# A change to a kernel

A Trainium2 kernel in raw Bass. Each change is traced through the code before it is run; then its result is given, and at the end why.

## The inputs

From the reference program:

~~~python
D_MODEL = 1024
BATCH = 1
SEQ = 512
DEPTH = 1
N_MEM = 256
CONV_CH = D_MODEL
CONV_WIDTH = 31
N_HEADS = 8
HEAD_DIM = D_MODEL // N_HEADS
ATTN_W = N_HEADS * HEAD_DIM
IDX_HEADS = 8
IDX_DIM = 64
TOPK_MAX = 256
Q_BLOCK = 128
X_HEADS = 4
X_HEAD_DIM = 128
X_W = X_HEADS * X_HEAD_DIM
D_FF = 4 * D_MODEL
EPS = 1e-6
IN_SIZES = (CONV_CH, CONV_CH, ATTN_W, ATTN_W, ATTN_W, IDX_HEADS * IDX_DIM, IDX_DIM, IDX_HEADS, D_MODEL, D_MODEL)
IN_WIDTH = sum(IN_SIZES)
ML_HEADS = 4
ML_QK = 64
ML_V = 128
ML_CONV = 4
ML_CHUNK = 64
MLA_HEADS = 8
MLA_NOPE = 64
MLA_ROPE = 32
MLA_V = 64
MLA_Q_RANK = 256
MLA_KV_RANK = 128
ROPE_THETA = 10000.0
D_FF_2 = 4 * D_MODEL
ML_WIDTH = ML_HEADS * ML_V
MLA_WIDTH = MLA_HEADS * MLA_V
MIX_WIDTH = ML_WIDTH + MLA_WIDTH
QK_COLS = 2 * ML_HEADS * ML_QK
GATE_COLS = 2 * ML_HEADS
IN_WIDTH_2 = QK_COLS + 2 * ML_WIDTH + GATE_COLS + MLA_Q_RANK + MLA_KV_RANK + MLA_ROPE
_drawn_inputs = setup_inputs
def setup_inputs(seed=0):
    out = dict(first_inputs(seed))
    for name, value in second_inputs(seed + 1).items():
        if name != "x":
            out[name + "_2"] = value
    return out
def setup_inputs(seed=0):
    import zlib
    import numpy as np
    out = dict(_drawn_inputs(seed))
    spreads = {}
    factors = {'norm_mix_g': 3.359,
     'b_gate': 8.0,
     'conv_ln_g': 5.128,
     'conv_ln_b': 5.342,
     'norm_x_g': 8.0,
     'norm_mem_g': 8.0,
     'conv_b_2': 15.195,
     'q_norm_2': 7.379,
     'kv_norm_2': 2.695,
     'norm_ffn_g': 4.187,
     'ml_head_norm_2': 7.511}
    for name, (base, spread) in spreads.items():
        noise = np.random.default_rng([zlib.crc32(name.encode()), seed]).standard_normal(out[name].shape)
        drawn = base * np.exp(spread * noise) if base else spread * noise
        out[name] = jnp.asarray(drawn.astype(out[name].dtype))
    for name, factor in factors.items():
        out[name] = (out[name] * factor).astype(out[name].dtype)
    return out
~~~

## The kernel

This version passes the check below. Parts that the changes do not touch are left out, as marked.

~~~python
from contextlib import ExitStack
import numpy as np
import concourse.bass as bass
from concourse import mybir
ALU = mybir.AluOpType
ACT = mybir.ActivationFunctionType
AX = mybir.AxisListType
F32 = mybir.dt.float32
F32R = mybir.dt.float32r
I32 = mybir.dt.int32
P = 128
D = 1024
KB = D // P
T = 512
TB = T // P
M = 256
MB = M // P
EPS = 1e-6
TAPS = 31
# ... lines 20 to 24 left out
XH = 4
# ... lines 26 to 29 left out
MLA_HEADS = 8
NOPE = 64
ROPE = 32
MLA_V = 64
# ... lines 34 to 39 stand in the diff
TAKEN_BELOW = -3.2e38
STAGES = [("MK", 4), ("MV", 4), ("QI", 4), ("KI", 1), ("C", 16), ("G", 16), ("V", 8), ("ATT", 16),
          ("CO", 8), ("AO", 8), ("MX", 8), ("QX", 4), ("OX", 4), ("FF1", 64), ("CQ", 2), ("CKV", 1),
          ("KR", 1), ("QK", 4), ("VM", 4), ("OM", 4), ("UQ", 2), ("UKV", 1), ("WO", 8), ("FF2", 64)]
CH = {}
_n = 0
for _name, _count in STAGES:
    CH[_name] = _n
    _n += _count
CHUNKS = _n
OUTS = [("MK", 4), ("MV", 2), ("QI", 4), ("KI", 1), ("C", 16), ("G", 16), ("V", 8), ("ATT", 16),
        ("CO", 8), ("AO", 8), ("MX", 8), ("QX", 4), ("OX", 8), ("FF1", 64), ("CQ", 2), ("CKV", 1),
        ("KR", 1), ("QK", 4), ("VM", 4), ("OM", 4), ("UQ", 8), ("UKV", 8), ("WO", 8), ("FF2", 64)]
O = {}
_n = 0
for _name, _count in OUTS:
    O[_name] = _n
    _n += _count
DVE_FROM = O["CO"]
# ... lines 59 to 69 left out
CONSTS = [("ident", P), ("ones", P), ("bias", T), ("maskT", P), ("misc", 8)]
# ... lines 71 to 87 left out
ln_sum logits_ready mean2 mem_added mem_scaled mem_squared mix_added mix_hi mix_ready ml_conv ml_decay
ml_den ml_diag ml_floor ml_gated ml_hi ml_inv ml_mrow ml_num ml_out ml_ready ml_root ml_rows ml_s ml_sT
ml_scale ml_spread ml_sq ml_sum ml_var norm2 o_gated o_hi o_ready ox_first pT_copied pT_ready p_inv
p_ready p_scaled pad_zeroed post_added post_first post_scaled post_summed pv_done q_moved q_roped qi_split qk_pad
# ... lines 92 to 98 stand in the diff
ML_END = ML_EVERY * (ML_HEADS - 1) - ML_LEAD + 13
LN_MEAN_AT, LN_VAR_AT, LN_SCALE_AT, LN_SILU_AT, LN_SPLIT_AT = 4, 9, 12, 16, 17
MEM_SCALE_AT = 26
def program(nc, stream, xT, memT, cols_in, consts_in, sel_in, pos_in, out):
    with ExitStack() as ctx:
# ... lines 104 to 123 left out
        values = at("values", [P, TB, D], H0)
# ... lines 125 to 127 left out
        ssq = at("ssq", [P, T], QK0 + 2048)
        sq = at("sq", [P, 2, T], QK0 + 4096)
        bias = at("bias", [P, TB, T], BIAS0)
        kxT = at("kxT", [P, XH, M], KX0)
        vx = at("vx", [P, MB, XH * P], KX0 + 4096)
# ... lines 133 to 198 left out
        mixed = at("mixed", [P, KB, T], C0)
# ... lines 200 to 206 left out
        ones = con("ones", P)
        eps = con("misc", 1, EPS_COL)
        ps = [ctx.enter_context(nc.psum_tensor(f"bank{i}", [P, 512], F32)) for i in range(8)]
        STAT = 4
# ... lines 211 to 213 left out
        chunk_done = sem("chunk_done")
        evac_act = sem("evac_act")
        evac_dve = sem("evac_dve")
# ... lines 217 to 221 left out
        sems = {n: sem(n) for n in SEMAPHORES.split()}
# ... lines 223 to 248 left out
        def _(sp):
# ... lines 250 to 254 left out
            with sp.Fori(1, CHUNKS // RING) as i:
                for j in range(RING):
                    sp.wait_ge(chunk_done, RING * i + j - (RING - 1))
# ... lines 258 to 260 left out
            for i in range(KB):
                if i in POOL_ADDS:
                    sp.wait_ge(sems["y_pool"], POOL_ADDS.index(i) + 1)
                else:
                    sp.wait_ge(sems["y_written"], len([j for j in range(i + 1) if j not in POOL_ADDS]))
# ... lines 266 to 268 left out
        def _(pool):
# ... lines 270 to 274 left out
            last = CH["FF2"] // RING
# ... lines 276 to 282 left out
            for j in range(KB):
                nc.gpsimd.tensor_tensor(res[:, j, :], res[:, j, :], col("norm_final_g", j).to_broadcast([P, T]),
                                        ALU.mult).then_inc(sems["x2_gained"], 1)
            for j in range(KB):
                pool.wait_ge(sems["x2_gained"], j + 1)
                nc.gpsimd.tensor_tensor(res[:, j, :], res[:, j, :], rstd[:, :], ALU.mult).then_inc(sems["x2_done"], 1)
# ... lines 289 to 298 left out
            for j in range(1, KB):
                pool.wait_ge(sems["post_scaled"], j + 1)
                pool.wait_ge(sems["x2_done"], KB)
# ... lines 302 to 307 left out
            for j in POOL_ADDS:
                pool.wait_ge(sems["y_scaled"], j + 1)
                nc.gpsimd.tensor_tensor(y_out[:, j, :], ffy[:, j, :], res[:, j, :], ALU.add
                                        ).then_inc(sems["y_pool"], 1)
        @block.tensor
        def _(pe):
            def mm(o, l, r, start=True, stop=True):
                return nc.tensor.matmul(o, l, r, start=start, stop=stop)
            def three(o, wh, wl, xh, xl, start, stop):
                mm(o, wh, xh, start, False)
                mm(o, wh, xl, False, False)
                return mm(o, wl, xh, False, stop)
            def bank_free(o, first=None):
                if (o if first is None else first) >= DVE_FROM + RING:
                    pe.wait_ge(evac_dve, o - RING + 1 - DVE_FROM)
                elif first is not None or RING <= o <= DVE_FROM:
                    pe.wait_ge(evac_act, o - RING + 1)
            def chunk(c, slot, o, bank, hi, lo, width=T, ready=None, base=0, first=None, ks=range(KB)):
                if ks[0] == 0:
                    pe.wait_ge(w_lo_done, c + 1)
                    if o is not None:
                        bank_free(o, first)
                for k in ks:
                    if ready is not None:
                        pe.wait_ge(ready, base + k + 1)
                    m = three(ps[bank][:, 0:width], w_slot(w_hi, slot, k), w_slot(w_lo, slot, k),
                              hi[:, k, 0:width], lo[:, k, 0:width], k == 0, k == KB - 1)
                if ks[-1] == KB - 1:
                    m.then_inc(chunk_done, 1)
            def stage(name, n, hi, lo, width=T, ready=None, base=0):
                c0, o0 = CH[name], O[name]
                if n <= RING:
                    for j in range(n):
                        chunk(c0 + j, (c0 + j) % RING, o0 + j, (o0 + j) % RING, hi, lo, width,
                              ready if j == 0 else None, base)
                    return
                with pe.Fori(0, n // RING) as i:
                    for j in range(RING):
                        chunk(RING * i + c0 + j, (c0 + j) % RING, RING * i + (o0 + j), (o0 + j) % RING,
                              hi, lo, width, ready if j == 0 else None, base, first=o0 + j)
            def token_major(c0, o0, blocks, hi, lo, ready=None, base=0, beside=None):
                for t in range(RING):
                    slot = (c0 + t) % RING
                    if beside is not None:
                        beside(t)
                    pe.wait_ge(w_lo_done, c0 + t + 1)
                    for b in range(blocks):
                        if t == 0:
                            bank_free(o0 + b)
                        for kk in range(2):
                            k = 2 * t + kk
                            if ready is not None and b == 0:
                                pe.wait_ge(ready, base + k + 1)
                            o = ps[(o0 + b) % RING][:, :]
                            xh, xl = hi[:, k, b * P:(b + 1) * P], lo[:, k, b * P:(b + 1) * P]
                            wh, wl = w_slot(w_hi, slot, kk, T), w_slot(w_lo, slot, kk, T)
# ... lines 364 to 369 stand in the diff
                    if s is not None:
# ... lines 371 to 381 stand in the diff
                    for tb in range(TB):
                        m = mm(ps[5][:, tb * P:(tb + 1) * P], ones, spread[:, tb, :])
                    m.then_inc(sems["scales_ready"], 1)
            def attend(G0, n_heads, score, value, hook=None):
# ... lines 386 to 391 left out
                def turn(n):
# ... lines 393 to 396 left out
                    for kb in range(keys_of(G, qb) // P):
                        r = slice(kb * P, (kb + 1) * P)
                        m = nc.tensor.transpose(ps[6 + U % 2][:, r], probs[:, U % 2, r], ident)
                    m.then_inc(sems["pT_ready"], 1)
                def values_out(n):
# ... lines 402 to 406 left out
                    for kb in range(nk):
                        m = mm(out_of(G)[0][:, qb * P:(qb + 1) * P], value(G, kb),
# ... lines 409 to 412 left out
                for n in range(n_units):
                    if n + 2 < n_units:
                        scores(n + 2)
                    if hook is not None:
# ... lines 417 to 424 left out
            token_major(CH["MV"], O["MV"], MB, mem_hi, mem_lo,
                        beside=lambda t: token_scales((sems["squares_added"], KB - 1), x_sq[:, 0, :], 1, t - 1))
# ... lines 427 to 430 left out
            mm(ps[4][:, 0:M], ones, mem_sq[:, 0, :])
            for b in range(MB):
# ... lines 433 to 440 left out
            m.then_inc(sems["wi_turned"], 1)
            for n in range(3 * IDX_HEADS):
# ... lines 443 to 446 left out
                o, keys, b = ps[6 + n % 2][:, 0:(qb + 1) * P], slice(0, (qb + 1) * P), slice(qb * P, (qb + 1) * P)
# ... lines 448 to 450 left out
                mm(o, qi_parts[:, h, b], ki_hi[:, keys], True, False)
                mm(o, qi_parts[r, h, b], ki_lo[r, keys], False, True).then_inc(sems["logits_ready"], 1)
            stage("C", 16, a_hi, a_lo)
            stage("G", 16, a_hi, a_lo)
            for half in range(2):
                token_major(CH["V"] + 4 * half, O["V"] + 4 * half, TB, a_hi, a_lo)
# ... lines 457 to 461 left out
            def conv_out_chunk(j, ks=range(KB)):
                c = CH["CO"] + j
                if ks[0] == 0 and j < 2:
                    pe.wait_ge(evac_act, DVE_FROM)
                elif ks[0] == 0:
                    pe.wait_ge(evac_dve, j - 1)
                chunk(c, c % RING, None, j % 2, b_hi, b_lo, ready=sems["convact_ready"] if j == 0 else None, ks=ks)
            def dsa_score(G, qb, o):
                pe.wait_ge(evac_act, O["ATT"] + 2 * G + 2)
                return mm(o, qT[:, G % 2, qb * P:(qb + 1) * P], kT[:, G % 2, 0:(qb + 1) * P])
            def dsa_hook(n):
# ... lines 473 to 479 left out
                if n in (LN_MEAN_AT, LN_VAR_AT):
                    pe.wait_ge(sems["ln_added"], (KB - 1) * (1 if n == LN_MEAN_AT else 2))
                    mm(ps[3][:, :], ones, ln_rstd[:, :]).then_inc(sems["ln_sum"], 1)
# ... lines 483 to 485 left out
            attend(DSA_G, HEADS, dsa_score,
                   lambda G, kb: values[:, kb, G * P:(G + 1) * P], dsa_hook)
# ... lines 488 to 490 left out
            pe.wait_ge(evac_dve, KB)
            stage("AO", KB, c_hi, c_lo, ready=sems["o_ready"])
            stage("MX", KB, a_hi, a_lo, ready=sems["mix_ready"])
            def xq_chunk(h, ks=range(KB)):
                if ks[0] == 0:
                    last = O["QX"] + (h - RING if h < XH - 1 else 0)
                    pe.wait_ge(evac_dve, last + 1 - DVE_FROM)
# ... lines 498 to 509 stand in the diff
                if h == 0 and qb < 2:
                    pe.wait_ge(sems["stat_root"], 3)
                return mm(o, qxT[:, h, qb * P:(qb + 1) * P], kxT[:, h, :])
            attend(X_G, XH, x_score, lambda G, kb: vx[:, kb, (G - X_G) * P:(G - X_G + 1) * P], x_hook)
            for j in range(XH):
                c = CH["OX"] + j
                pe.wait_ge(w_lo_done, c + 1)
                for r in range(2):
                    o = O["OX"] + 2 * j + r
                    bank_free(o)
                    for k in range(XH):
                        if j == 0 and r == 0:
                            pe.wait_ge(sems["o_ready"], X_G + k + 1)
                        m = three(ps[o % RING][:, :], w_slot(w_hi, c % RING, r * XH + k),
                                  w_slot(w_lo, c % RING, r * XH + k), xo_hi[:, k, :], xo_lo[:, k, :],
                                  k == 0, k == XH - 1)
                    if r == 0:
                        m.then_inc(sems["ox_first"], 1)
                m.then_inc(chunk_done, 1)
# ... lines 529 to 542 left out
            def norm_ffn(k):
                if k == KB - 1:
                    stat(3, STAT, [(sems["ssq_added"], 2 * KB, ssq[:, :])])
            feed_forward("FF1", 0, 1, norm_ffn)
            stage("CQ", 2, a_hi, a_lo, ready=sems["hg_ready"], base=2 * KB)
            stat(4, STAT, [(sems["ssq_added"], 3 * KB, ssq[:, :])])
# ... lines 549 to 552 left out
            for tb in range(TB):
                m = nc.tensor.transpose(ps[6][:, tb * P:(tb + 1) * P], ssq[:, tb * P:(tb + 1) * P], ident)
            m.then_inc(sems["rt_turned"], 1)
            stage("QK", 4, a_hi, a_lo)
            stat(6, STAT, [(sems["cq_squared"], k + 1, cq_sq[:, k, :]) for k in range(2)])
# ... lines 558 to 560 left out
            for t in range(2):
                c = CH["UQ"] + t
                pe.wait_ge(w_lo_done, c + 1)
                for j in range(4):
# ... lines 565 to 572 left out
                    if j < 3:
                        m.then_inc(sems["uq_out"], 1)
                m.then_inc(chunk_done, 1)
# ... lines 576 to 584 left out
            for j in range(TB):
# ... lines 586 to 590 left out
                m.then_inc(chunk_done if j == TB - 1 else sems["kv_values_done"], 1)
# ... lines 592 to 598 left out
            pe.wait_ge(evac_dve, O["WO"] - DVE_FROM)
# ... lines 600 to 604 left out
            def ml_step(h, st):
# ... lines 606 to 619 left out
                if 4 <= st < 4 + TB:
# ... lines 621 to 626 left out
                    part = sT[:, u % 2, 0:T - jb * P]
                    mm(num[:, jb * P:T], v_ml[:, jb, h * ML_V:(h + 1) * ML_V], part, jb == 0, jb == TB - 1)
                    for qb in range(jb, TB):
                        m = mm(dn[:, qb:qb + 1], part[:, (qb - jb) * P:(qb - jb + 1) * P], ones[:, 0:1],
                               jb == 0 and qb == 0, jb == TB - 1)
                    m.then_inc(sems["ml_out"], 1)
                if st == 8:
                    pe.wait_ge(sems["ml_sq"], h + 1)
                    pe.wait_ge(sems["ml_den"], h + 1)
                    for tb in range(TB):
                        m = mm(dn[:, TB + tb:TB + tb + 1], ml_square[:, tb * P:(tb + 1) * P], ones[:, 0:1])
                    m.then_inc(sems["ml_sum"], 1)
                if st == 10:
                    pe.wait_ge(sems["ml_spread"], h + 1)
                    for tb in range(TB):
                        m = mm(dn[:, tb * P:(tb + 1) * P], ones, ml_spread[:, tb, :])
# ... lines 643 to 646 left out
            def mla_score(G, qb, o):
# ... lines 648 to 651 left out
                return mm(o, qh[0:NOPE + ROPE, h, qb * P:(qb + 1) * P], kh[0:NOPE + ROPE, h, 0:(qb + 1) * P])
# ... lines 653 to 658 left out
            for j in range(KB):
                c, o = CH["WO"] + j, O["WO"] + j
# ... lines 661 to 663 left out
                for k in order:
                    if j == 0 and k < ML_HEADS:
                        pe.wait_ge(sems["ml_ready"], k + 1)
                    elif j == 0:
                        pe.wait_ge(sems["o_ready"], MLA_G + 2 * (k - ML_HEADS) + 2)
# ... lines 669 to 681 stand in the diff
            rounded = [0]
            def round_chunk(c, slot, turn):
                act.wait_ge(raw_landed[slot], 16 * turn)
                if not isinstance(c, int) or c >= RING:
                    act.wait_ge(chunk_done, c - (RING - 1))
# ... lines 687 to 691 left out
                    rounded[0] += 1
            def root(n, dst, bank, scale, width=T, sums=None):
                if sums is None:
                    act.wait_ge(sems["stat_ready"], n + 1 if n < 9 else n)
# ... lines 696 to 703 stand in the diff
                def exps(n):
                    U, G, qb = 4 * G0 + n, G0 + n // 4, n % 4
                    act.wait_ge(sems["s_masked"], U + 1)
                    if U >= 2:
                        act.wait_ge(sems["pT_ready"], U - 1)
                    r = slice(0, keys_of(G, qb))
                    A.activation(probs[:, U % 2, r], ps[4 + U % 2][:, r], ACT.Exp, bias=negmax[:, U % 2:U % 2 + 1],
                                 scale=-1.0, accum_out=rowsum[:, U % 2:U % 2 + 1]).then_inc(sems["p_ready"], 1)
                def turned(n):
# ... lines 713 to 716 left out
                    r = slice(0, keys_of(G, qb))
# ... lines 718 to 724 left out
                for n in range(n_units):
                    if hook is not None:
# ... lines 727 to 732 left out
                    if after is not None:
# ... lines 734 to 747 left out
            for k in range(KB):
                A.activation(x_sq[:, k, :], res[:, k, :], ACT.Square).then_inc(sems["squares"], 1)
                if k == 1:
                    empty(CH["MK"], O["MK"], kxT[:, 0, :], width=M)
                    round_to(CH["MK"] + 1)
            for j in range(1, XH):
                empty(CH["MK"] + j, O["MK"] + j, kxT[:, j, :], width=M)
                if j == 2:
                    root(0, ncol[:, :], STAT, 1.0 / D, TB)
                round_to(CH["MK"] + j + 1)
            for k in range(KB):
                act.wait_ge(sems["start_scaled"], k + 1)
                A.copy(a_hi[:, k, :], res[:, k, :]).then_inc(sems["start_hi"], 1)
# ... lines 761 to 767 stand in the diff
                act.wait_ge(chunk_done, CH["QI"] + j + 1)
                bank = ps[(O["QI"] + j) % RING]
                A.copy(qi_parts[low, 2 * j, :], bank[low, :])
                A.copy(qi_parts[high, 2 * j + 1, :], bank[high, :]).then_inc(evac_act, 1)
            round_to(CH["KI"])
            act.wait_ge(chunk_done, CH["KI"] + 1)
# ... lines 774 to 786 left out
            root(1, mem_rstd[:, :], 4, 1.0 / D, M + MB)
            for j in range(16):
                c, o = CH["C"] + j, O["C"] + j
                round_to(c)
                act.wait_ge(chunk_done, c + 1)
# ... lines 792 to 795 left out
            for j in range(16):
                c, o = CH["G"] + j, O["G"] + j
                round_to(c)
                act.wait_ge(chunk_done, c + 1)
                gate = (gate_c if j < KB else gate_a)[:, j % KB, :]
                A.activation(gate, ps[o % RING][:, :], ACT.Sigmoid, bias=col("b_gate", j)).then_inc(evac_act, 1)
            for half in range(2):
# ... lines 803 to 809 stand in the diff
                act.wait_ge(chunk_done, c + 1)
                dst = (qT if n % 2 == 0 else kT)[:, (n // 2) % 2, :]
                A.copy(dst, ps[n % 2][:, :]).then_inc(evac_act, 1)
            def dsa_hook(n):
# ... lines 814 to 820 left out
                if LN_MEAN_AT < n <= LN_MEAN_AT + KB // 2:
                    for k in range(2 * (n - LN_MEAN_AT) - 2, 2 * (n - LN_MEAN_AT)):
                        act.wait_ge(sems["centred"], k + 1)
                        A.activation(ln_sq[:, k, :], conv_io[:, k, :], ACT.Square).then_inc(sems["ln_squared"], 1)
# ... lines 825 to 848 left out
            def residual(e, hset, i, gain, dst_hi, done, src=None, gain_g=None):
                src = res if src is None else src
                act.wait_ge(*done)
                if dst_hi is not None:
                    A.activation(dst_hi[:, i, :], src[:, i, :], ACT.Copy, scale=gain).then_inc(sems["hg_hi"], 1)
                if e == 4 and i >= 2:
                    act.wait_ge(sems["post_summed"], i - 1)
# ... lines 856 to 862 stand in the diff
                        act.wait_ge(sems["ssqg_added"], i)
                    A.activation(sq_g[:, :], src[:, i, :], ACT.Square, scale=gain_g).then_inc(sems["res_sqg"], 1)
            for j in range(KB):
                round_to(CH["MX"] + j)
                residual(0, 0, j, col("norm_x_g", j), b_hi, (evac_dve, O["MX"] + j + 1 - DVE_FROM))
            round_to(CH["QX"])
            root(2, rstd[:, :], STAT, 1.0 / D)
# ... lines 870 to 873 left out
            attend(X_G, XH, x_hook)
            for j in range(KB):
                round_to(CH["OX"] + j // 2)
                residual(1, 1, j, col("norm_ffn_g", j), a_hi, (evac_dve, O["OX"] + j + 1 - DVE_FROM))
            root(3, rstd[:, :], STAT, 1.0 / D)
            def ff_group(name, s, g, last=None, beside=None):
                c0, o0 = CH[name], O[name]
                for j in range(2 * KB):
                    if beside is not None:
# ... lines 883 to 889 left out
                    if j < KB:
                        f = g * KB + (32 * s + j)
                        act.wait_ge(evac_dve, g * 16 + (o0 + j + 1 - DVE_FROM))
# ... lines 893 to 895 left out
                        A.activation(ff_f[:, j % 2, :], ff_t[:, j % 2, :], ACT.Square).then_inc(sems["f_sq"], 1)
                        act.wait_ge(sems["f_sq"], f + 1)
                        A.copy(b_hi[:, j, :], ff_f[:, j % 2, :]).then_inc(sems["f_hi"], 1)
                    elif last is not None:
                        last(j - KB, g * 16 + (o0 + j))
            def feed_forward(name, s, last, beside=None):
# ... lines 902 to 905 left out
                ff_group(name, s, FF_GROUPS - 1, last)
# ... lines 907 to 909 left out
            rr = slice(NOPE, NOPE + ROPE)
# ... lines 911 to 922 left out
            A.activation(sq[:, 0, :], sq[:, 0, :], ACT.Sqrt, bias=eps).then_inc(sems["stat_root"], 1)
            round_to(CH["CKV"])
            for i in range(3):
                act.wait_ge(evac_dve, O["CQ"] + i + 1 - DVE_FROM)
                A.activation(cq_sq[:, i, :], cq[:, i, :], ACT.Square).then_inc(sems["cq_squared"], 1)
                round_to(CH["CQ"] + 1 + i)
            act.wait_ge(evac_dve, O["KR"] + 1 - DVE_FROM)
# ... lines 930 to 953 left out
            def open_gate(j):
                act.wait_ge(evac_dve, O["OM"] + j + 1 - DVE_FROM)
# ... lines 956 to 962 left out
            for t in range(2):
                c, o = CH["UQ"] + t, O["UQ"] + 4 * t
                round_to(c)
                act.wait_ge(sems["uq_out"], 3 * t + 3)
                A.copy(qh[0:NOPE, 4 * t + 1, :], ps[(o + 2) % RING][NOPE:2 * NOPE, :]).then_inc(sems["q_moved"], 1)
                act.wait_ge(chunk_done, c + 1)
# ... lines 969 to 980 left out
            def ml_step(h, st):
# ... lines 982 to 998 left out
                if st == 7:
# ... lines 1000 to 1002 left out
                    A.activation(ml_square[:, :], ps[0][:, :], ACT.Square).then_inc(sems["ml_sq"], 1)
# ... lines 1004 to 1014 left out
            for n in range(-ML_LEAD, 0):
                ml_hook(n)
            attend(MLA_G, MLA_HEADS, after=ml_hook)
            for n in range(4 * MLA_HEADS, ML_END):
# ... lines 1019 to 1025 stand in the diff
                         (sems["post_added"], j) if j else (sems["post_first"], 1))
            root(9, rstd[:, :], STAT, 1.0 / D, sums=(sems["post_summed"], KB))
            feed_forward("FF2", 1, lambda i, o: residual(
                5, None, i, None, None, (evac_dve, o + 1 - DVE_FROM), src=ffy))
            root(10, ncol[:, :], STAT, 1.0 / D, TB)
        @block.vector
        def _(dve):
# ... lines 1033 to 1039 left out
            def spread_columns(c, dst, done):
                for tb in range(TB):
                    m = V.tensor_scalar(dst[:, tb, :], ident, c[:, tb:tb + 1], None, ALU.mult)
                m.then_inc(done, 1)
            def token_scales(n, count):
                inverse(n, ncol[:, :])
                spread_columns(ncol, spread, sems["spread_done"])
                dve.wait_ge(sems["scales_ready"], count)
# ... lines 1048 to 1051 left out
            def attend(G0, n_heads, hook=None):
                n_units = 4 * n_heads
                def mask(n):
# ... lines 1055 to 1059 left out
                    r = slice(0, keys_of(G, qb))
# ... lines 1061 to 1094 left out
            for k in range(1, KB):
                dve.wait_ge(sems["squares"], k + 1)
# ... lines 1097 to 1127 left out
            dve.wait_ge(sems["wi_turned"], 1)
            V.tensor_copy(wiT[:, :, :], ps[5][:, 0:TB * IDX_HEADS].rearrange("p (t h) -> p t h", t=TB)
                          ).then_inc(sems["wi_copied"], 1)
            dve.wait_ge(sems["wi_copied"], 1)
# ... lines 1132 to 1164 left out
            with dve.Fori(0, KB // 2) as r:
# ... lines 1166 to 1171 left out
                for k in range(TAPS):
                    for e in range(2):
# ... lines 1174 to 1182 left out
                        last = k == TAPS - 1
                        V.scalar_tensor_tensor(out=blk(conv_io, e, 0, T) if last else acc, in0=u, scalar=w,
                                               in1=acc, op0=ALU.mult, op1=ALU.add
                                               ).then_inc(sems["conv_done"] if last else sems["tap_done"], 1)
            def gate_conv(j):
                dve.wait_ge(chunk_done, CH["CO"] + j + 1)
                V.tensor_tensor(gate_c[:, j, :], ps[j % 2][:, :], gate_c[:, j, :], ALU.mult).then_inc(evac_dve, 1)
            def dsa_hook(n):
# ... lines 1191 to 1199 left out
                if n == MEM_SCALE_AT + 2:
                    for b in range(MB):
                        V.tensor_scalar(vx[:, b, :], vx[:, b, :], mem_rstd[:, M + b:M + b + 1], None, ALU.mult
# ... lines 1203 to 1223 left out
                if n in (LN_VAR_AT + 1, LN_VAR_AT + 2):
                    dve.wait_ge(sems["ln_root"], 1)
                    half = ln_rstd[:, (n - LN_VAR_AT - 1) * (T // 2):(n - LN_VAR_AT) * (T // 2)]
                    V.reciprocal(half, half).then_inc(sems["ln_inv"], 1)
# ... lines 1228 to 1241 left out
            for j in range(KB):
                dve.wait_ge(chunk_done, CH["AO"] + j + 1)
                V.tensor_tensor(gate_a[:, j, :], ps[(O["AO"] + j) % RING][:, :], gate_a[:, j, :], ALU.mult
                                ).then_inc(evac_dve, 1)
                dve.wait_ge(evac_dve, O["AO"] + j + 1 - DVE_FROM)
                V.tensor_tensor(gate_c[:, j, :], gate_c[:, j, :], gate_a[:, j, :], ALU.add).then_inc(sems["mix_added"], 1)
                dve.wait_ge(sems["mix_hi"], j + 1)
# ... lines 1249 to 1255 stand in the diff
                else:
                    dve.wait_ge(sems["ssq_added"], n)
                    V.tensor_tensor(ssq[:, :], ssq[:, :], sq[:, i % 2, :], ALU.add).then_inc(sems["ssq_added"], 1)
# ... lines 1259 to 1263 left out
            def accumulate(o, t, i, own=True):
                if own:
                    dve.wait_ge(evac_dve, o - DVE_FROM)
                V.tensor_tensor(t[:, i, :], ps_of(o), t[:, i, :], ALU.add).then_inc(evac_dve, 1)
            dve.wait_ge(x_again, 16)
            for j in range(KB):
                dve.wait_ge(chunk_done, CH["MX"] + j + 1)
# ... lines 1271 to 1274 left out
            def x_queries(h):
                dve.wait_ge(chunk_done, CH["QX"] + h + 1)
                V.tensor_tensor(qxT[:, h, :], ps[(3, 0, 1, 3)[h]][:, :], rstd[:, :], ALU.mult).then_inc(evac_dve, 1)
            def x_hook(n):
                if n % 4 == 1 and n // 4 + 1 < XH:
                    x_queries(n // 4 + 1)
            x_queries(0)
            attend(X_G, XH, x_hook)
            for j in range(KB):
                if j % 2 == 0:
                    dve.wait_ge(sems["ox_first"], j // 2 + 1)
                else:
                    dve.wait_ge(chunk_done, CH["OX"] + j // 2 + 1)
# ... lines 1288 to 1291 left out
            def ff_group(name, s, g, dst, last=None, beside=None):
                c0, o0 = CH[name], O[name]
                for j in range(2 * KB):
                    if beside is not None:
                        beside(j)
                    dve.wait_ge(chunk_done, g * 16 + (c0 + j + 1))
                    o = g * 16 + (o0 + j)
                    bank = ps[(o0 + j) % RING][:, :]
                    if j < KB:
# ... lines 1301 to 1304 left out
                        V.scalar_tensor_tensor(out=ff_t[:, j % 2, :], in0=bank, scalar=0.0, in1=rstd[:, :],
                                               op0=ALU.max, op1=ALU.mult).then_inc(evac_dve, 1)
# ... lines 1307 to 1309 left out
                    else:
                        i = j - KB
                        if s == 1 and isinstance(g, int) and g == 0:
                            V.tensor_copy(dst[:, i, :], bank).then_inc(evac_dve, 1)
                        else:
                            dve.wait_ge(evac_dve, g * 16 + (o0 + j - DVE_FROM))
                            V.tensor_tensor(dst[:, i, :], bank, dst[:, i, :], ALU.add).then_inc(evac_dve, 1)
# ... lines 1317 to 1338 left out
            def rotary(j):
# ... lines 1340 to 1343 left out
                if KB < j < KB + 3:
                    dst, turn_off, off = ((sinT, 0.0, 0.0), (cosT, 0.25, float(np.pi / 2)))[j - KB - 1]
# ... lines 1346 to 1348 left out
                    src = ang
                    for i, part in enumerate((PI_HI, PI_MID, PI_LO)):
                        stepwise(V.scalar_tensor_tensor(out=dst, in0=kq, scalar=-part, in1=src, op0=ALU.mult,
                                                        op1=ALU.add), n + 3 + i)
                        src = dst
                    stepwise(V.tensor_scalar(dst, dst, off, PI_SAFE, ALU.add, ALU.min), n + 6)
                    V.tensor_scalar(dst, dst, -PI_SAFE, None, ALU.max).then_inc(sems["angles"], 1)
# ... lines 1356 to 1363 left out
            V.tensor_tensor(sq[:, 0, :], rstd[:, :], rstd[:, :], ALU.mult).then_inc(sems["norm2"], 1)
# ... lines 1365 to 1369 left out
            V.tensor_tensor(rt[:, :], sq[:, 0, :], rstd[:, :], ALU.mult).then_inc(sems["rt_done"], 1)
            dve.wait_ge(sems["rt_done"], 1)
            for i in range(2):
                dve.wait_ge(chunk_done, CH["CQ"] + i + 1)
                V.tensor_tensor(cq[:, i, :], ps_of(O["CQ"] + i), rt[:, :], ALU.mult).then_inc(evac_dve, 1)
            dve.wait_ge(chunk_done, CH["CKV"] + 1)
            V.tensor_tensor(cq[:, 2, :], ps_of(O["CKV"]), rt[:, :], ALU.mult).then_inc(evac_dve, 1)
            dve.wait_ge(chunk_done, CH["KR"] + 1)
            V.tensor_tensor(krT[:, :], ps_of(O["KR"]), rt[:, :], ALU.mult).then_inc(evac_dve, 1)
# ... lines 1379 to 1383 left out
            for j in range(4):
                dve.wait_ge(chunk_done, CH["QK"] + j + 1)
                V.tensor_tensor(qk_in[:, j, ML_TAPS - 1:], ps_of(O["QK"] + j), rt[:, :], ALU.mult
                                ).then_inc(evac_dve, 1)
                dve.wait_ge(evac_dve, O["QK"] + j + 1 - DVE_FROM)
# ... lines 1389 to 1422 left out
            for b in range(TB):
                dve.wait_ge(chunk_done, CH["VM"] + 4)
                V.tensor_scalar(v_ml[:, b, :], ps_of(O["VM"] + b), rtcol[:, b:b + 1], None, ALU.mult
                                ).then_inc(evac_dve, 1)
# ... lines 1427 to 1431 left out
            for j in range(4):
                dve.wait_ge(chunk_done, CH["OM"] + j + 1)
                V.tensor_tensor(ogate[:, j, :], ps_of(O["OM"] + j), rt[:, :], ALU.mult).then_inc(evac_dve, 1)
            for t in range(2):
                o = O["UQ"] + 4 * t
                for i, table in enumerate((cosT, sinT)):
                    dve.wait_ge(sems["uq_out"], 3 * t + i + 1)
                    if t == 1:
                        dve.wait_ge(sems["rope_q"], 1)
                    V.tensor_tensor(rot[:, i, :], ps_of(o + i), table, ALU.mult).then_inc(evac_dve, 1)
                dve.wait_ge(evac_dve, o + 2 - DVE_FROM)
                V.tensor_tensor(qrot[:, t, :], rot[:, 0, :], rot[:, 1, :], ALU.add).then_inc(sems["rope_q"], 1)
                for i in range(2):
                    dve.wait_ge(sems["q_moved"], 2 * t + i + 1)
                    V.tensor_copy(qh[0:NOPE, 4 * t + 2 * i, :], ps_of(o + 2 + i)[0:NOPE, :]).then_inc(evac_dve, 1)
            V.tensor_copy(kh[rr, 0, :], krT[rr, :]).then_inc(sems["rope_done"], 1)
            for j in range(4):
                dve.wait_ge(sems["kv_odd"], j + 1)
                V.tensor_copy(kh[0:NOPE, 2 * j, :], ps_of(O["UKV"] + j)[0:NOPE, :]).then_inc(evac_dve, 1)
            for j in range(TB):
                if j < TB - 1:
                    dve.wait_ge(sems["kv_values_done"], j + 1)
                else:
                    dve.wait_ge(chunk_done, CH["UKV"] + 1)
                V.tensor_copy(v_mla[:, j, :], ps_of(O["UKV"] + 4 + j)).then_inc(evac_dve, 1)
# ... lines 1457 to 1459 left out
            def ml_step(h, st):
# ... lines 1461 to 1469 left out
                if 3 <= st < 3 + TB:
# ... lines 1471 to 1476 left out
                    w = slice(0, T - jb * P)
# ... lines 1478 to 1516 left out
                ml_hook(n)
            attend(MLA_G, MLA_HEADS, ml_hook)
            for n in range(4 * MLA_HEADS, ML_END):
                ml_hook(n)
            for j in range(KB):
                dve.wait_ge(chunk_done, CH["WO"] + j + 1)
                V.tensor_copy(mixed[:, j, :], ps_of(O["WO"] + j)).then_inc(evac_dve, 1)
                add_square(3, j)
            token_scales(8, 2)
            for j in range(KB):
                V.scalar_tensor_tensor(out=mixed[:, j, :], in0=mixed[:, j, :], scalar=col("norm_post_mix_2", j),
                                       in1=ps[5][:, :], op0=ALU.mult, op1=ALU.mult).then_inc(sems["post_scaled"], 1)
                if j == 0:
                    dve.wait_ge(sems["x2_done"], KB)
                    dve.wait_ge(sems["post_scaled"], 1)
                    V.tensor_tensor(res[:, 0, :], res[:, 0, :], mixed[:, 0, :], ALU.add).then_inc(sems["post_first"], 1)
# ... lines 1533 to 1538 left out
            def add_last(j):
                if j not in POOL_ADDS:
                    dve.wait_ge(sems["y_scaled"], j + 1)
                    V.tensor_tensor(y_out[:, j, :], ffy[:, j, :], res[:, j, :], ALU.add).then_inc(sems["y_written"], 1)
            token_scales(10, 3)
            for j in range(KB):
                V.scalar_tensor_tensor(out=ffy[:, j, :], in0=ffy[:, j, :], scalar=col("norm_post_mlp_2", j),
                                       in1=ps[5][:, :], op0=ALU.mult, op1=ALU.mult).then_inc(sems["y_scaled"], 1)
# ... lines 1547 to 1554 left out
def _stream(i):
    w1, w2 = i["w_in"][0], i["w_in_2"][0]
    kv, chunks = i["wx_kv"][0], []
    def blocks(w, n, c0=0):
        chunks.extend(_block(w, slice(c0 + P * j, c0 + P * (j + 1))) for j in range(n))
    def rows(w, c0):
        chunks.extend(_block(w[2 * P * t:2 * P * (t + 1)], slice(c0, c0 + T)) for t in range(4))
# ... lines 1562 to 1566 left out
    blocks(kv, 4)
    rows(kv, T)
    blocks(w1, 4, qi0)
    ki = np.zeros((D, P), w1.dtype)
    ki[:, 0:IDX_DIM + IDX_HEADS] = w1[:, ki0:g0]
    blocks(ki, 1)
    for j in range(KB):
        blocks(w1, 1, cg + P * j)
        blocks(w1, 1, ca + P * j)
# ... lines 1576 to 1680 left out
~~~

## The check

Each version is built for the chip and then run in the instruction-level simulator with its race detector on. The run must end, and the outputs must be finite and agree with the reference within bounds. A version can fail by a data race, a semaphore race, a deadlock, NaN or inf, wrong values, a read of memory that it has not written, or a refusal by the build. The simulator fills memory that was never written with NaN and refuses most reads of bytes that still belong to an earlier tile.

## Change 1, to the kernel above

~~~diff
--- before.py
+++ after.py
@@ -34,6 +34,7 @@
 FF_GROUPS = 4
 RING = 4
 AHEAD = 3
+X_FILLED = (0, 2, 3, 5, 6, 7, 8, 9)
 POOL_ADDS = (0, 2, 4)
 MASKED = -3.0e38
 TAKEN = -3.4e38
@@ -92,7 +93,7 @@
 qk_silu relu_ready res_sq res_sqg rope_done rope_q rope_step row_step rstd_ready rt_cols rt_done
 rt_turned s_masked s_ready scales_ready score_added score_masked sines spread_done squares squares_added
 ssq_added ssqg_added start_hi start_ready start_scaled stat_ready stat_root tap_done topk_done topk_step
-uq_out wi_copied wi_turned x2_done x2_gained y_pool y_scaled y_written
+uq_out wi_copied wi_turned x2_done x2_gained y_pool y_scaled y_written rows_done
 """
 CO_BESIDE = 3
 ML_EVERY, ML_LEAD = 7, 2
@@ -364,6 +365,8 @@
                             mm(o, xh, wh, k == 0, False)
                             mm(o, xh, wl, False, False)
                             m = mm(o, xl, wh, False, k == KB - 1)
+                        if t == RING - 1 and b < blocks - 1:
+                            m.then_inc(sems["rows_done"], 1)
                     m.then_inc(chunk_done, 1)
             def stat(n, bank, parts, width=T):
                 for k, (s, v, part) in enumerate(parts):
@@ -371,11 +374,16 @@
                         pe.wait_ge(s, v)
                     m = mm(ps[bank][:, 0:width], ones, part, k == 0, k == len(parts) - 1)
                 m.then_inc(sems["stat_ready"], 1)
-            def token_scales(squares, src, n, part=None):
+            def token_scales(squares, src, n, part=None, last=None):
                 if part in (None, 0):
                     pe.wait_ge(*squares)
+                    if last is not None:
+                        pe.wait_ge(*last[0])
                     for tb in range(TB):
-                        m = mm(ps[STAT][:, tb:tb + 1], src[:, tb * P:(tb + 1) * P], ones[:, 0:1])
+                        b = slice(tb * P, (tb + 1) * P)
+                        m = mm(ps[STAT][:, tb:tb + 1], src[:, b], ones[:, 0:1], True, last is None)
+                        if last is not None:
+                            m = mm(ps[STAT][:, tb:tb + 1], last[1][:, b], ones[:, 0:1], False, True)
                     m.then_inc(sems["stat_ready"], 1)
                 if part in (None, 1):
                     pe.wait_ge(sems["spread_done"], n)
@@ -498,12 +506,12 @@
                 chunk(CH["QX"] + h, (CH["QX"] + h) % RING, None, (3, 0, 1, 3)[h], b_hi, b_lo,
                       ready=sems["hg_ready"] if h == 0 else None, ks=ks)
             def x_hook(n):
-                quarter = n + 2 + 4
-                if quarter < XH * 4:
+                if n in X_FILLED:
+                    quarter = 2 * 4 + X_FILLED.index(n)
                     xq_chunk(quarter // 4, range(2 * (quarter % 4), 2 * (quarter % 4) + 2))
             xq_chunk(0)
             stat(2, STAT, [(sems["ssq_added"], KB, ssq[:, :])])
-            xq_chunk(1, range(4))
+            xq_chunk(1)
             def x_score(G, qb, o):
                 h = G - X_G
                 pe.wait_ge(evac_dve, O["QX"] + h + 1 - DVE_FROM)
@@ -669,13 +677,13 @@
                     m = three(ps[o % RING][:, :], w_slot(w_hi, c % RING, k), w_slot(w_lo, c % RING, k),
                               a_hi[:, k, :], a_lo[:, k, :], k == order[0], k == order[-1])
                 m.then_inc(chunk_done, 1)
-            token_scales((sems["ssq_added"], 4 * KB), ssq, 2)
+            token_scales((sems["ssq_added"], 4 * KB - 1), ssq, 2, last=((sems["res_sq"], 4 * KB), sq[:, (KB - 1) % 2, :]))
             def norm_pre_mlp(k):
                 pe.wait_ge(sems["res_sq"], 4 * KB + k + 1)
                 mm(ps[STAT][:, :], ones, sq[:, k % 2, :], k == 0, k == KB - 1).then_inc(sems["post_summed"], 1)
             feed_forward("FF2", 1, 3, norm_pre_mlp)
             pe.wait_ge(sems["rstd_ready"], 10)
-            token_scales((sems["ssq_added"], 5 * KB), ssq, 3)
+            token_scales((sems["ssq_added"], 5 * KB - 2), ssq, 3, last=((sems["res_sq"], 6 * KB), sq[:, (KB - 1) % 2, :]))
         @block.scalar
         def _(act):
             A = nc.scalar
@@ -696,8 +704,11 @@
                 else:
                     act.wait_ge(*sums)
                 A.activation(dst, ps[bank][:, 0:width], ACT.Sqrt, bias=eps, scale=scale).then_inc(sems["stat_root"], 1)
-            def empty(c, o, dst, rows=slice(0, P), width=T):
-                act.wait_ge(chunk_done, c + 1)
+            def empty(c, o, dst, rows=slice(0, P), width=T, row_block=None):
+                if row_block is None:
+                    act.wait_ge(chunk_done, c + 1)
+                else:
+                    act.wait_ge(sems["rows_done"], row_block + 1)
                 A.copy(dst, ps[o % RING][rows, 0:width]).then_inc(evac_act, 1)
             def attend(G0, n_heads, hook=None, after=None):
                 n_units = 4 * n_heads
@@ -761,7 +772,7 @@
                 if k % 2 == 0:
                     round_to(CH["MV"] + 1 + k // 2)
             for b in range(MB):
-                empty(CH["MV"] + 3, O["MV"] + b, vx[:, b, :])
+                empty(CH["MV"] + 3, O["MV"] + b, vx[:, b, :], row_block=b if b < MB - 1 else None)
             low, high = slice(0, IDX_DIM), slice(IDX_DIM, 2 * IDX_DIM)
             for j in range(4):
                 round_to(CH["QI"] + j)
@@ -803,7 +814,8 @@
                 for t in range(4):
                     round_to(CH["V"] + 4 * half + t)
                 for b in range(TB):
-                    empty(CH["V"] + 4 * half + 3, O["V"] + 4 * half + b, values[:, b, half * T:(half + 1) * T])
+                    empty(CH["V"] + 4 * half + 3, O["V"] + 4 * half + b, values[:, b, half * T:(half + 1) * T],
+                          row_block=MB - 1 + half * (TB - 1) + b if b < TB - 1 else None)
             def empty_qk(n):
                 c = CH["ATT"] + n
                 round_to(c)
@@ -856,7 +868,7 @@
                 elif e == 5 and i < 2:
                     act.wait_ge(sems["post_summed"], KB - 1 + i)
                 elif KB * e + i >= 2:
-                    act.wait_ge(sems["ssq_added"], KB * (e if e < 5 else 4) + i - 1)
+                    act.wait_ge(sems["ssq_added"], KB * (e if e < 5 else 4) + i - 1 - (e == 5))
                 A.activation(sq[:, i % 2, :], src[:, i, :], ACT.Square).then_inc(sems["res_sq"], 1)
                 if gain_g is not None:
                     if i >= 1:
@@ -1019,7 +1031,12 @@
                 ml_hook(n)
             for j in range(KB):
                 round_to(CH["WO"] + j)
-                residual(3, None, j, None, None, (evac_dve, O["WO"] + j + 1 - DVE_FROM), src=mixed)
+                if j < KB - 1:
+                    residual(3, None, j, None, None, (evac_dve, O["WO"] + j + 1 - DVE_FROM), src=mixed)
+                else:
+                    act.wait_ge(chunk_done, CH["WO"] + j + 1)
+                    act.wait_ge(sems["ssq_added"], 4 * KB - 2)
+                    A.activation(sq[:, j % 2, :], ps[(O["WO"] + j) % RING][:, :], ACT.Square).then_inc(sems["res_sq"], 1)
             root(8, ncol[:, :], STAT, 1.0 / D, TB)
             for j in range(KB):
                 residual(4, 3, j, col("norm_pre_mlp_2", j), a_hi,
@@ -1249,7 +1266,9 @@
                 V.tensor_tensor(a_lo[:, j, :], gate_c[:, j, :], a_hi[:, j, :].bitcast(F32), ALU.subtract
                                 ).then_inc(sems["mix_ready"], 1)
             def add_square(e, i):
-                n = KB * (e if e < 5 else 4) + i
+                if e >= 3 and i == KB - 1:
+                    return
+                n = KB * (e if e < 5 else 4) + i - (e == 5)
                 dve.wait_ge(sems["res_sq"], KB * e + i + 1)
                 if i == 0:
                     V.tensor_copy(ssq[:, :], sq[:, 0, :]).then_inc(sems["ssq_added"], 1)
~~~

### Trace

1. Hunks in order.
- Adds `X_FILLED = (0, 2, 3, 5, 6, 7, 8, 9)` and semaphore `rows_done`.
- PE `token_major`: at `t == RING - 1`, blocks `b < blocks - 1` increment `rows_done`.
- PE `token_scales`: optional `last`, a second matmul per column of `ps[STAT]`.
- PE `x_hook`: query quarters 8..15 at hooks in `X_FILLED`; `xq_chunk(1)` whole up front; banks 3, 0, 1, 3.
- PE final `token_scales` calls: `ssq_added` 31 and 38, `res_sq` 32 and 48, operand `sq[:, 1, :]`.
- ACT `empty`: `row_block` waits on `rows_done`; used for MV and V.
- ACT `residual`: the `ssq_added` count drops by 1 for `e == 5`.
- ACT WO loop: for j = 7, Square reads the PSUM bank directly.
- DVE `add_square`: skips i = 7 for e >= 3; count drops by 1 for e = 5.

2. `rows_done` counts. The callers are MV (2 blocks, 1 increment), V half 0 and half 1 (3 each), and presumably VM later. MV b = 0 waits for 1. V half 0 has `row_block` = 1, 2, 3, so waits for 2, 3, 4; half 1 has 4, 5, 6, so waits for 5, 6, 7. These match the increments. The increment is on the last matmul of block b with `k == KB - 1`. The last block alone carries `chunk_done`, so no instruction gets two increments. ACT reads bank `(o0 + b) % 4` while PE writes `(o0 + b + 1) % 4` and later banks: distinct. The next stage reuses a bank only after a wait on `evac_act`. All increments come from PE matmuls; the Trainium skill, TensorE page, states that matmuls complete in program order.

3. `token_scales` with `last`. For tb = 0: a start matmul on column 0, then an accumulating one on column 0. For tb = 1 the start clears the written-bits of bank 4, but column 0 is already finished and its data stays. Each pair is adjacent, so no group is cut. The sum is `ssq` plus the eighth square, as before.

4. `ssq_added` counts. e = 0..2 give 24. e = 3 gives i = 0..6, so 31 = `4 * KB - 1`. For e = 5, n = 31 + i; i = 1 waits for 32, which i = 0 supplies; i = 6 brings the count to 38 = `5 * KB - 2`. ACT e = 5, i = 2 waits for 32 + 2 − 1 − 1 = 32, the read of `sq[:, 0]` by i = 0; i = 7 waits for 37, the add of i = 5. The j = 7 Square of WO waits for 30, the add of i = 5 (24 + 6), the last reader of `sq[:, 1]`. `res_sq` is 32 after e = 3 and 48 after e = 5. All consistent.

5. Reuse of `sq[:, 1]` after PE reads it. The next writer is `residual(4, ..., 1)`, which follows `root(8, ...)` on ACT. `root` waits on `stat_ready`, incremented by the last matmul of `token_scales` into `ps[STAT]`. That wait closes it. For e = 4, i < 2 the third branch waits for `ssq_added` 32 + i − 1: 31 at i = 0, but 32 at i = 1.

6. Is 32 reachable at e = 4, i = 1? The chain is `if e == 4 and i >= 2`, `elif e == 5 and i < 2`, `elif KB * e + i >= 2: act.wait_ge(sems["ssq_added"], KB * (e if e < 5 else 4) + i - 1 - (e == 5))`. The printed lines run from line 855 straight into the diff context at 856, so no other branch stands between them. For e = 4, i = 1: the first test fails (i < 2), the second fails, the third holds, and the value is 8·4 + 1 − 1 − 0 = 32. In the passing code e = 3 brought the count to 32, so this wait was met. Now e = 3 ends at 31.

7. Who gives the 32nd increment? Only `add_square(5, 0)`; e = 4 gives none, as the count `KB * (e if e < 5 else 4)` shows. It waits for `res_sq >= KB * 5 + 0 + 1 = 41`. At the stuck point `res_sq` is 33: 32 plus e = 4, i = 0. ACT is the only engine that increments `res_sq`, and it stands at the wait ahead of the Square for i = 1. PE `norm_pre_mlp(1)` waits for `res_sq >= 34` and stops too. ACT waits on DVE, and DVE waits on ACT: a deadlock on every schedule that reaches this point.

8. An earlier place: the j = 7 Square. ACT does `act.wait_ge(chunk_done, CH["WO"] + j + 1)` and reads `ps[(O["WO"] + 7) % RING]`. DVE does `dve.wait_ge(chunk_done, CH["WO"] + j + 1)` and then `V.tensor_copy(mixed[:, j, :], ps_of(O["WO"] + j))` on the same bank, all 128 partitions. The old `residual` waited on `evac_dve`; that wait went with it. ACT's other wait, `ssq_added >= 30`, is raised by `add_square(3, 5)`, which precedes the copies of j = 6 and 7 on DVE. DVE's wait in `add_square(3, 6)` is `res_sq >= 31`, ahead of the j = 7 Square, and `add_square(3, 7)` returns at once. Nothing orders the two reads. Both are released by the same `chunk_done` increment, so they overlap in time. The Trainium skill, PSUM page, states that a ScalarE read with a VectorE read on one bank and quadrant raises the collision error. In UQ and UKV, where the two read different quadrants of one bank, the passing code orders them all the same: the DVE copy waits on `q_moved` or `kv_odd` after the ACT copy. This is a bank conflict, and it comes before step 7 in execution.

9. Is the bank's reuse ordered? PE next writes that bank in FF2, after `token_scales` waits for `res_sq >= 32`, which the Square increments. That side is closed.

10. `x_hook`. Head 2 runs at n = 0, 2, 3, 5 and head 3 at n = 6..9. DVE `x_queries(n // 4 + 1)` runs at n = 1, 5, 9: head 2 at n = 5 needs the chunk finished at PE hook 5, head 3 at n = 9 needs hook 9. PE issues `scores(n + 2)` before the hook: head 2 is first scored at n = 6, head 3 at n = 10, both after the chunk. Head 2 starts at n = 0 on bank 1 with `last = O["QX"] - 2`, an MX output. `O["MX"]` = 107, `O["QX"]` = 115; output 113 is bank 1, as needed. The position of the DVE hook inside `attend` is left out, so a cycle there cannot be traced.

11. Weighing. Two faults stand. The unordered ACT and DVE reads of the bank of the last WO output are met first, and no semaphore orders them on any schedule. The unreachable `ssq_added >= 32` follows shortly after and is certain if the run gets there. The Trainium skill does not say whether a simulator reports a read against a read, or whether a build finds the wait first. The check counts a PSUM bank conflict as a race, so the forecast is a race at the j = 7 Square, with the deadlock of step 7 as the close alternative.

Verdict before the run: it fails with a data race (chance of passing: 2 in 100).

### Result

The version failed with a data race.

~~~text
PsumBankConflict: PSUM bank conflict (core 0): Activation READ(bank2) and the earlier DVE READ(bank2) both use PSUM bank 2, partitions 0-31, and nothing orders them: the earlier instruction is DVE instruction #1219 and engine Activation is only synchronized with DVE instructions through #1217.
Prior Instruction I-11435 : DVE TensorCopy wait:S[chunk_done]>=192 out=[dt.float32@mixed_136_set+3584:[[4096, 128], [1, 512]]] in=[dt.float32@bank2_set:[[512, 128], [1, 512]]]  update:S[evac_dve]++1
Current Instruction I-7979 : ACT Activation wait:S[ssq_added]>=30 out=[dt.float32@sq_68_set+512:[[1024, 128], [1, 512]]] in=[dt.float32@bank2_set:[[512, 128], [1, 512]], 0, 1, 0] func=ActivationFunctionType.Square  update:S[res_sq]++1
~~~

## Trying a fix

Step 8 found this: ACT's Square for WO j = 7, after `ssq_added` 30, and DVE's copy after `chunk_done` 192 both read bank2. DVE must wait for `res_sq` 32. Steps 6 and 7 hold too: `ssq_added` 32 at e = 4, i = 1 must become 31.

~~~diff
--- before.py
+++ after.py
@@ -869,5 +869,5 @@
                     act.wait_ge(sems["post_summed"], KB - 1 + i)
                 elif KB * e + i >= 2:
-                    act.wait_ge(sems["ssq_added"], KB * (e if e < 5 else 4) + i - 1 - (e == 5))
+                    act.wait_ge(sems["ssq_added"], KB * (e if e < 5 else 4) + i - 1 - (e >= 4))
                 A.activation(sq[:, i % 2, :], src[:, i, :], ACT.Square).then_inc(sems["res_sq"], 1)
                 if gain_g is not None:
@@ -1540,4 +1540,6 @@
             for j in range(KB):
                 dve.wait_ge(chunk_done, CH["WO"] + j + 1)
+                if j == KB - 1:
+                    dve.wait_ge(sems["res_sq"], 4 * KB)
                 V.tensor_copy(mixed[:, j, :], ps_of(O["WO"] + j)).then_inc(evac_dve, 1)
                 add_square(3, j)
~~~

The Square needs only the adds up to i = 5, so DVE's new wait closes no cycle and the copy follows the Square. At e = 4 the waits become 30 and 31; PE's earlier wait for 31 and `root(8, ...)` already protect both halves of `sq`. The copy's later reader on DVE is ordered through `spread_done` and `scales_ready`. The remaining risk is a left-out count of `ssq_added` or a later fault that the first one hid. Chance of passing: 86 in 100.

The patched version passed the check.

The run confirms that the patched version passes the simulator; it was not run on a chip. The patch cures the bank conflict and gives up the overlap of copy and Square. "DVE must wait for `res_sq` 32" is too strong: ACT waiting on `evac_dve` after the copy would also order them. "must become 31" is too: `root(8, ...)` already protects `sq`. No run tested the `(e >= 4)` hunk alone, so the need for it rests on the count in steps 6 and 7, not on a run.

## Why change 1 failed

The Trainium skill, "PSUM — Partial Sum Buffer", gives the rule that decides: two engines that access one bank and quadrant at the same time collide, a read against a read included. A chip is harmed too: the page reports the collision error and wrong data for colliding readers. Before the change `residual(3, ...)` squared `mixed` in SBUF after waiting on `evac_dve`, so ScalarE never read the bank that VectorE was copying.

The trace in hindsight. The forecast was right, and step 8 decided it. Its words "so they overlap in time" say too much: a shared `chunk_done` wait lets the two reads overlap but does not make them do so, and the missing order is what the message reports. Step 10 miscounts two offsets: summing `OUTS` gives `O["MX"]` = 83 and `O["QX"]` = 91, not 107 and 115, so the output that head 2 waits for is 89, not 113. Output 89 is still an MX output on bank 1, so the step's conclusion stands. The result settles step 11's doubt: the simulator reports a read against a read, and the build did not refuse the unreachable wait. The deadlock of steps 6 and 7 was not reached in a run; the patched version lowers the waits at e = 4 to 30 and 31. Step 2 on VM and step 10 on a cycle rested partly on left-out lines; the patched version keeps `rows_done` and `x_hook` as changed and ends in the simulator.

To carry over. When a read moves from an SBUF copy to the PSUM bank itself, list every other engine that reads or writes that bank in the same quadrants and find what orders the two; a shared wait on the producer orders neither. When increments of a counting semaphore are removed, recount every wait on it, including phases that only wait.
